# A change to a kernel

A Trainium2 kernel in raw Bass. Each change is traced through the code before it is run; then its result is given, and at the end why.

## The inputs

From the reference program:

~~~python
D_MODEL = 1024
BATCH = 1
SEQ = 128
DEPTH = 2
DEC_BATCH = 1
DEC_SEQ = 512
PAST_LEN = 128
GRID_W = 64
N_MIXERS = 2
N_DA = (DEPTH + 1) // 2
N_ML = DEPTH // 2
DA_HEADS = 8
DA_DK = 64
DA_DV = 2 * DA_DK
DA_QK = DA_HEADS * 2 * DA_DK
DA_V = DA_HEADS * DA_DV
ML_HEADS = 4
ML_DK = D_MODEL // 2 // ML_HEADS
ML_DV = D_MODEL // ML_HEADS
ML_QK = ML_HEADS * ML_DK
ML_V = ML_HEADS * ML_DV
ML_GATES = 2 * 2 * ML_HEADS
ML_IN = 2 * ML_QK + 2 * ML_V + ML_GATES
ML_CHUNK = 64
CONV_W = 3
D_FF = 2816
Q_BLOCK = 128
ROPE_THETA = 10000.0
ALPHA = (2 * DEPTH) ** 0.25
BETA = (8 * DEPTH) ** -0.25
EPS = 1e-5
kernel_name = 'hybrid_diffattn_mlstm_dit_step'
~~~

The reference program's inputs, by name, type and shape:

~~~text
x_prompt: float32 [1, 128, 1024]
x_sample: float32 [1, 512, 1024]
c: float32 [1, 1024]
cache_k: float32 [1, 1, 128, 8, 2, 64]
cache_v: float32 [1, 1, 128, 8, 128]
state_C: float32 [1, 1, 2, 4, 128, 256]
state_n: float32 [1, 1, 2, 4, 128]
state_m: float32 [1, 1, 2, 4]
c_ctx: float32 [1024]
ada_w: float32 [2, 1024, 6144]
ada_b: float32 [2, 6144]
ln_g: float32 [2, 2, 1024]
ln_b: float32 [2, 2, 1024]
da_w_qkv: float32 [1, 1024, 3072]
da_lam: float32 [1, 4, 64]
da_subln: float32 [1, 128]
da_w_o: float32 [1, 1024, 1024]
ml_w_in: float32 [1, 1024, 3088]
ml_conv_w: float32 [1, 3, 1024]
ml_conv_b: float32 [1, 1024]
ml_b_gate: float32 [1, 16]
ml_norm_w: float32 [1, 4, 256]
ml_w_out: float32 [1, 1024, 1024]
ffn_w_up: float32 [2, 1024, 5632]
ffn_conv_w: float32 [2, 3, 5632]
ffn_conv_b: float32 [2, 5632]
ffn_w_down: float32 [2, 2816, 1024]
~~~

## The kernel

This version passes the check below. Parts that the changes do not touch are left out, as marked.

~~~python
import math
from contextlib import ExitStack
import numpy as np
import concourse.bass as bass
from concourse import mybir
F32 = mybir.dt.float32
F32R = mybir.dt.float32r
ALU = mybir.AluOpType
ACT = mybir.ActivationFunctionType
AX = mybir.AxisListType
P = 128
D = 1024
KT = D // P
CTX, LAT = 128, 512
PAST = 128
C0, L0 = 0, CTX
TP = CTX + LAT
# ... lines 18 to 20 left out
WMAX = GH * P
DA_HEADS, DK = 8, 64
# ... lines 23 to 28 left out
QSCALE = DK ** -0.5
# ... lines 30 to 53 left out
V_COND = V_LAM + 4 * DK
# ... lines 55 to 73 left out
PART = {1: ((HALF, TP, 1),), 0: ((C0, L0, 0), (L0, HALF, 1))}
PIECES = ((0, 0, L0, 0, 0), (0, L0, HALF, L0, 1), (1, 0, HALF, HALF, 1))
SPANS = ((C0, C0 + CTX, 0), (L0, L0 + LAT, 1))
def _turn_uses():
    order = []
    for h in range(DA_HEADS):
        if h:
            order.append(("t", 5 * h - 1))
        if h == DA_HEADS - 1:
            order.append(("v", h))
        order += [("t", 5 * h), ("t", 5 * h + 1), ("t", 5 * h + 2), ("t", 5 * h + 3)]
        if h < DA_HEADS - 1:
            order.append(("v", h))
        if h:
            order.append(("r", h - 1))
    order += [("t", 5 * DA_HEADS - 1), ("r", DA_HEADS - 1)]
# ... lines 90 to 95 stand in the diff
    if what == "k":
        return 3 * h if h else 1
    return min(3 * h + 4, 3 * DA_HEADS - 1)
QKV_ORDER = [at for _, at in sorted((_qkv_unit(what, h), 3 * h + c) for h in range(DA_HEADS) for c, what in enumerate("qkv"))]
GROWS = 100
GR = 36
G_MAX, G_E0, G_MIN, G_WS = 0, 5, 10, 15
ABS_ROWS, A_ROWS, MAX_ROWS = 1, 2, 3
def _ml_uses():
    order = [("a", 0), ("a", 1), ("g", 0)]
    for h in range(ML_HEADS):
        if h:
            order.append(("t", 5 * h - 1))
        order += [("k", h), ("t", 5 * h)]
        if h:
            order.append(("c", h - 1))
        order.append(("t", 5 * h + 1))
        if h:
            order.append(("s", h - 1))
        order += [("n", h), ("t", 5 * h + 2), ("t", 5 * h + 3)]
    order += [("t", 5 * ML_HEADS - 1), ("c", ML_HEADS - 1), ("s", ML_HEADS - 1)]
    return {u: n for n, u in enumerate(order)}
# ... lines 118 to 125 left out
ML_ORDER = [at for _, at in sorted((_ml_unit(what, h), 6 * h + c) for h in range(ML_HEADS)
                                   for c, what in enumerate(("q", "k", "v0", "v1", "o0", "o1")))]
GCOL = ((0, 4), (32, 12), (64, 0), (96, 8))
def hybrid_step(nc, a, o):
    ctx = ExitStack()
    with ctx:
        def sb(name, shape, dt=F32, scope=ctx):
            return scope.enter_context(nc.sbuf_tensor(name, shape, dt))
# ... lines 134 to 140 left out
        wraw = [sb(f"wraw{k}", [P, WMAX]) for k in range(2)]
# ... lines 142 to 160 left out
        h32t = sb("h32t", [P, 2, TP])
        h32 = [h32t[:, k, :] for k in range(2)]
# ... lines 163 to 175 left out
            sqj = [sb(f"sqj{k}", [P, TP], F32, s) for k in range(2)]
            with ExitStack() as g:
                wnh = [sb(f"wnh{k}", [P, D], F32R, g) for k in range(2)]
                wnl = [sb(f"wnl{k}", [P, D], F32R, g) for k in range(2)]
            fwr = [sb(f"fwr{k}", [P, 2, 512], F32, s) for k in range(FS)]
            frow = sb("frow", [P, 512], F32, s)
        with ExitStack() as s:
            awr = [sb(f"awr{k}", [P, 2, 512], F32, s) for k in range(5)]
            behind = sb("behind", [P, 9448], F32, s)
            awr += [sb(f"awr{k}", [P, 2, 512], F32, s) for k in range(5, AS)]
            arow = sb("arow", [P, 512], F32, s)
        with ExitStack() as s:
            O32 = sb("O32", [P, KT, TP], F32, s)
# ... lines 189 to 205 stand in the diff
            Ah = sb("Ah", [P, 5, LAT], F32R, s)
            Al = sb("Al", [P, 5, LAT], F32R, s)
            Aph = sb("Aph", [P, CTX], F32R, s)
# ... lines 209 to 218 stand in the diff
            mQl = sb("mQl", [P, TP], F32R, s)
            mKh = sb("mKh", [P, TP + P + 2], F32R, s)
            mKl = sb("mKl", [P, TP + P + 2], F32R, s)
            mVh = sb("mVh", [P, 5, MDV], F32R, s)
            mVl = sb("mVl", [P, 5, MDV], F32R, s)
            mCh = sb("mCh", [P, 2, MDV], F32R, s)
            mCl = sb("mCl", [P, 2, MDV], F32R, s)
            mAh = sb("mAh", [P, 6, 2 * P], F32R, s)
            mAl = sb("mAl", [P, 6, 2 * P], F32R, s)
            mAph = sb("mAph", [P, P], F32R, s)
            mApl = sb("mApl", [P, P], F32R, s)
            with ExitStack() as g:
                wgf = sb("wgf", [P, KT, 16], F32, g)
                wgh = sb("wgh", [P, KT, GROWS], F32R, g)
                wgl = sb("wgl", [P, KT, GROWS], F32R, g)
            mW = sb("mW", [P, 2, LAT], F32, s)
# ... lines 235 to 258 left out
        with ExitStack() as s:
            pj.append(ps("pj1", [P, 2, 512], s))
# ... lines 261 to 272 left out
        with ExitStack() as s:
            psS = ps("psS", [P, 3 * 512], s)
# ... lines 275 to 288 left out
        tile_done = sem("tile_done")
        pj_copied = sem("pj_copied")
# ... lines 291 to 319 left out
        roped, qk_hi, qk_ready, v_hi = (sem(n) for n in ("roped", "qk_hi", "qk_ready", "v_hi"))
# ... lines 321 to 334 left out
        def cols_of(c):
            return slice(c * HALF, (c + 1) * HALF)
# ... lines 337 to 340 left out
        def _(sp):
# ... lines 342 to 345 left out
            def load(src, pair, k, width, first=False):
                if not first:
                    sp.wait_ge(w_lo, 2 * pair + (k - 1 - 2 * away[0]))
                sp.dma_start(wraw[k][:, 0:width], src).then_inc(w_landed[k], 16)
# ... lines 350 to 363 left out
            def load_last():
                for u in range(4 * (NB - NP)):
# ... lines 366 to 369 left out
                    elif u == 3:
                        sp.wait_ge(qk_ready, 2 * DA_HEADS)
# ... lines 372 to 387 left out
            def swap(n, w):
                sp.wait_ge(pj_copied, _qkv_unit("qk"[w], n) + 1)
                sp.wait_ge(roped, 2 * n + w)
                half = DK // 4
                for b in range(P // half):
                    c = b ^ 1
                    sp.dma_start(sx[half * b:half * (b + 1), 0:LAT], h32t[half * c:half * (c + 1), w, L0:L0 + LAT]).then_inc(swapped, 16)
            def load_half(half):
                for u in range(8, 16):
                    if u >= AS:
                        sp.wait_ge(aw_used, u - AS + 1)
                    c = slice(256 * half, 256 * half + 256)
# ... lines 400 to 461 left out
            for v, at in enumerate(ML_ORDER):
# ... lines 463 to 472 left out
            for i, c in enumerate(HALVES):
                for n, j in enumerate(ORDER if i else range(KT)):
# ... lines 475 to 481 left out
        def _(pool):
# ... lines 483 to 485 left out
            def split_run(base, n, width):
                def body(i):
                    for k in range(2):
                        pool.wait_ge(w_hi, 2 * i + (base + k + 1 - 2 * away[0]))
                        nc.gpsimd.tensor_tensor(wlo[k][:, 0:width], wraw[k][:, 0:width],
                                                whi[k][:, 0:width].bitcast(F32), ALU.subtract).then_inc(w_lo, 1)
# ... lines 492 to 504 left out
            def part_lo_split(n):
                pool.wait_ge(part_hi, n + 1)
                nc.gpsimd.tensor_tensor(wlo[0][:, 0:CUT * P], wraw[0][:, 0:CUT * P], whi[0][:, 0:CUT * P].bitcast(F32),
                                        ALU.subtract).then_inc(part_lo, 1)
            def out_split(base, n, width, first):
                for i in range(first, KT):
# ... lines 511 to 513 left out
                    nc.gpsimd.tensor_tensor(wlo[k][:, c0:width], wraw[k][:, c0:width],
                                            whi[k][:, c0:width].bitcast(F32), ALU.subtract).then_inc(w_lo, 1)
# ... lines 516 to 531 left out
            def split_spare(base, k):
                pool.wait_ge(w_hi, base + k + 1 - 2 * away[0])
                nc.gpsimd.tensor_tensor(wnl[k][:, :], wraw[k][:, 0:D], wnh[k][:, :].bitcast(F32), ALU.subtract).then_inc(w_lo, 1)
            def h_lo(n):
                for i, h in enumerate(HALVES):
                    c = cols_of(h)
                    for j in range(KT):
                        pool.wait_ge(hh_hi, KT * (2 * n + i) + j + 1)
                        nc.gpsimd.tensor_tensor(Hl[:, j, c], h32[j % 2][:, c], Hh[:, j, c].bitcast(F32), ALU.subtract).then_inc(hh_lo, 1)
# ... lines 541 to 545 left out
            def split_one(v, width):
                pool.wait_ge(w_hi, v + 1 - 2 * away[0])
                nc.gpsimd.tensor_tensor(wlo[v % 2][:, 0:width], wraw[v % 2][:, 0:width],
                                        whi[v % 2][:, 0:width].bitcast(F32), ALU.subtract).then_inc(w_lo, 1)
# ... lines 550 to 561 left out
            for j in range(KT):
# ... lines 563 to 565 left out
                nc.gpsimd.tensor_tensor(Hl[:, j, :], O32[:, j, :], Hh[:, j, :].bitcast(F32), ALU.subtract).then_inc(o_ready, 1)
# ... lines 567 to 586 left out
            for j in range(KT):
# ... lines 588 to 592 left out
                nc.gpsimd.tensor_tensor(Hl[:, j, :], O32m[:, j, :], Hh[:, j, :].bitcast(F32), ALU.subtract).then_inc(o_ready, 1)
# ... lines 594 to 606 left out
            for j in SIDE:
                x = X[:, j, c]
                nc.gpsimd.tensor_tensor(x, x, ss[:, c], ALU.subtract)
# ... lines 610 to 615 left out
        def _(pe):
            mm = nc.tensor.matmul
            away = [0]
            def tile(pair, k, ks, n_k=KT, src=None, pairs=1, read=None, spare=None, terms=(0, 1, 2), weights=None, halves=(0, 1),
# ... lines 620 to 632 left out
                for j in ks:
                    wh, wl = (w[:, j * P:(j + 1) * P] for w in spare or (whi[k], wlo[k]))
                    for n in terms:
                        w, x = ((wh, hi), (wl, hi), (wh, lo))[n]
                        for c in halves:
                            last = mm(out[:, c, 0:HALF], w, x[:, j, c * HALF:(c + 1) * HALF],
# ... lines 639 to 651 left out
            def block(b, n, out, conds, bufs, landed, used, at, kps=range(4)):
                for kp in kps:
                    u = at + kp
                    pe.wait_ge(landed[u % len(bufs)], 16 * (u // len(bufs) + 1))
                    for r in range(2):
                        g = 32 * ((2 * kp + r) % 4)
                        last = mm(out[g:g + 32, :], conds[:, 2 * kp + r, PAD - 2 * b:PAD - 2 * b + 32], bufs[u % len(bufs)][:, r, :],
# ... lines 659 to 664 left out
            def ada_half(half, units):
                if half:
                    pe.wait_ge(row_copied, 2)
                c = slice(256 * half, 256 * half + 256)
                for u in units:
# ... lines 670 to 674 left out
                    for r in range(2):
                        g = 32 * ((2 * kp + r) % 4)
                        last = mm(prow[1][g:g + 32, c], condp[:, 2 * kp + r, PAD - 2 * b:PAD - 2 * b + 32], awr[u % AS][:, r, c],
# ... lines 678 to 684 left out
            def last_turn():
                pe.wait_ge(lrow_copied, 1)
                for q in range(4):
                    last = mm(lmod[:, q, :], v32[:, L0 + q * P:L0 + (q + 1) * P], pick[:, 0:8], start=True, stop=True)
                last.then_inc(lrow_turned, 1)
            def ada_turn(k):
                pe.wait_ge(row_copied, k + 1)
                at = 4 if k in (1, 2) else 0
                for q in {1: (0, 1), 2: (2, 3)}.get(k, range(4)):
                    last = mm(pmod[k // 3][:, q, at:at + 4], arow[:, q * P:(q + 1) * P], pick[:, 0:4],
# ... lines 695 to 698 left out
            def ffn_turn(half):
                pe.wait_ge(frow_copied, half + 1)
                for q in range(4):
                    last = mm(pfmod[:, q, :], frow[:, q * P:(q + 1) * P], pick[:, :], start=True, stop=True)
                last.then_inc(frow_turned, 1)
            def mean_stats(n, i):
# ... lines 705 to 708 left out
                mm(st_mu[:, c, 0:HALF], mean_w[:, :], sx[:, cols_of(c)], start=True, stop=True).then_inc(mu_done, 1)
            def square_stats(n, i):
                c = HALVES[i]
                pe.wait_ge(ss_half, 2 * n + i + 1)
                mm(st_va[:, c, 0:HALF], mean_w[:, :], ss[:, cols_of(c)], start=True, stop=True).then_inc(va_done, 1)
# ... lines 714 to 726 left out
            def norm_pair(pair, n, behind):
                for i, c in enumerate(HALVES):
# ... lines 729 to 796 left out
            for _ in range(WARM):
                mm(pspare[:, 0, 0:KT * (PAD + 32)], ones[:, :], kept, start=True, stop=True)
            def qkv(v, ks):
                tile(v // 2, v % 2, ks)
            def scores(h, st):
                idx, par, i = 5 * h + st, h % 2, QT[st]
                if idx > 0:
                    pe.wait_ge(exp_ready, idx)
                if idx == 1:
                    pe.wait_ge(mods_ready, 1)
                if i == 4:
                    pe.wait_ge(qk_ready, 2 * h + 2)
                    spans = [(0, C0, C0 + CTX, 0), (640, C0, C0 + CTX, 1)]
                    q0 = C0
                else:
# ... lines 812 to 823 stand in the diff
            def t_wait(use):
                if use > 0:
                    pe.wait_ge(t_free, use)
            def turn(h, st):
                idx = 5 * h + st
                pe.wait_ge(att_ready, idx + 1)
                t_wait(USE["t", idx])
                for c in range(1 if st == 0 else 5):
                    last = nc.tensor.transpose(psT[:, :, :].rearrange("p a b -> p (a b)")[:, c * P:(c + 1) * P],
                                               pr[idx % 2][:, 0, c * P:(c + 1) * P], ident[:, :])
                last.then_inc(t_full, 1)
            def values_ctx(h):
                par = h % 2
                pe.wait_ge(t_free, max(USE["t", 5 * h], USE["v", h]) + 1)
                if h > 0:
                    pe.wait_ge(o_free, 2 * h)
                for n, (v_, t_) in enumerate(((Vh, Aph), (Vh, Apl), (Vl, Aph))):
                    last = mm(psO[:, 0:CTX], v_[par][:, 5, :], t_[:, :], start=(n == 0), stop=(n == 2))
                last.then_inc(o_full, 1)
            def values_lat(h):
                par = h % 2
                pe.wait_ge(t_free, USE["t", 5 * h + 4] + 1)
                pe.wait_ge(o_free, 2 * h + 1)
                for c in range(5):
                    for n, (v_, t_) in enumerate(((Vh, Ah), (Vh, Al), (Vl, Ah))):
                        last = mm(psO[:, :], v_[par][:, c, :], t_[:, c, :], start=(c == 0 and n == 0),
                                  stop=(c == 4 and n == 2))
                last.then_inc(o_full, 1)
            def rms(h):
                pe.wait_ge(osq_ready, h + 1)
                t_wait(USE["r", h])
                for c in range(2):
                    last = mm(psT[:, c, 0:HALF], ones[:, :], ss[:, c * HALF:(c + 1) * HALF], start=True, stop=True)
                last.then_inc(t_full, 1)
            def turn_v(h):
                pe.wait_ge(pj_copied, _qkv_unit("v", h) + 1)
                t_wait(USE["v", h])
                for c in range(5):
                    col = L0 + c * P if c < 4 else C0
# ... lines 863 to 920 left out
            def cross(w):
# ... lines 922 to 925 left out
                mm(crossed_qk[w], cross_w, h32[w][:, L0:L0 + LAT], start=True, stop=True).then_inc(crossed, 1)
# ... lines 927 to 1005 left out
            def gates(j, terms, c):
                for n in terms:
                    x, w = ((Hh, wgh), (Hh, wgl), (Hl, wgh))[n]
                    last = mm(mT[0:GROWS, c, 0:HALF], w[:, j, :], x[:, j, c * HALF:(c + 1) * HALF],
                              start=(j == 0 and n == 0), stop=(j == KT - 1 and n == 2))
                return last
            def rows(h, d):
                pe.wait_ge(gate_steps, A_ROWS)
                m_wait(("a", 2 * h + d))
                r = slice(32 * d, 32 * d + ML_HEADS)
                pick_h = ident[r, 32 * d + h:32 * d + h + 1].to_broadcast([ML_HEADS, P])
                mm(flatT[:, 0:LAT], pick_h, Ar[r, L0:L0 + LAT], start=True, stop=True)
                mm(flatT[:, LAT:LAT + P], pick_h, Ar[r, C0:C0 + CTX], start=True, stop=True).then_inc(mt_full, 1)
            def gate_tables():
                pe.wait_ge(gx_ready, 1)
                m_wait(("g", 0))
                for q, t in enumerate((3, 4, 5)):
                    for i in range(5):
                        c = L0 + i * P if i < 4 else C0
# ... lines 1025 to 1027 left out
            def m_scores(h, st):
# ... lines 1029 to 1033 left out
                q0 = C0 if i == 4 else L0 + i * P
                spans = [(C0, C0 + CTX)] if i == 4 else [(L0, L0 + LAT), (L0 + LAT, L0 + LAT + P + 2)]
                for bank, (k0, k1) in enumerate(spans):
                    for n, (q, kk) in enumerate(((mQh, mKh), (mQh, mKl), (mQl, mKh))):
                        last = mm(mS[:, bank, 0:k1 - k0], q[:, q0:q0 + P], kk[:, k0:k1], start=(n == 0), stop=(n == 2))
# ... lines 1039 to 1045 left out
            def m_turn_v(h, w):
# ... lines 1047 to 1051 left out
                v = (h32 if h else hOt)[w]
                for c in range(5):
                    col = L0 + c * P if c < 4 else C0
                    last = nc.tensor.transpose(flatO[:, c * P:(c + 1) * P], v[:, col:col + P], ident[:, :])
                last.then_inc(mv_full, 1)
            def m_turn_k(h):
                m_wait(("k", h))
                nc.tensor.transpose(flatT[:, 0:P], h32[1][:, C0:C0 + CTX], ident[:, :]).then_inc(mt_full, 1)
            def m_values(h, part):
# ... lines 1061 to 1067 left out
                for w in range(2):
                    dv = slice(w * P, (w + 1) * P)
# ... lines 1070 to 1074 left out
                    for c, (vh, vl, th, tl) in enumerate(terms):
                        for n, (v_, t_) in enumerate(((vh, th), (vh, tl), (vl, th))):
                            last = mm(mO[:, w, 0:P if part == 0 else 2 * P], v_, t_, start=(c == 0 and n == 0),
                                      stop=(c == len(terms) - 1 and n == 2))
                last.then_inc(mo_full, 1)
            def m_states(h):
                pe.wait_ge(mt_free, MUSE["k", h] + 1)
                m_wait(("n", h))
                for d in range(2):
                    last = mm(mT[:, d, 0:MDV + 2], kw[:, d, :], vc[:, :], start=True, stop=True)
                last.then_inc(mt_full, 1)
            def m_mean(h):
                pe.wait_ge(mo_free, 3 * h + 3)
                m_wait(("c", h))
                for c in range(2):
                    for w in range(2):
                        last = mm(mT[:, c, 0:HALF], ones[:, :], hO[:, w, c * HALF:(c + 1) * HALF], start=(w == 0), stop=(w == 1))
                last.then_inc(mt_full, 1)
            def m_square_sum(h):
                pe.wait_ge(msq_ready, h + 1)
                m_wait(("s", h))
                for c in range(2):
                    for w, sq in enumerate((ss[:, c * HALF:(c + 1) * HALF], rs[:, c, :])):
                        last = mm(mT[:, c, 0:HALF], ones[:, :], sq, start=(w == 0), stop=(w == 1))
# ... lines 1099 to 1196 left out
        def _(act):
            fn = nc.scalar.activation
            away = [0]
            def split(pair, k, width=D, guard=True, free=None):
# ... lines 1201 to 1203 left out
                nc.scalar.copy(whi[k][:, 0:width], wraw[k][:, 0:width]).then_inc(w_hi, 1)
            def evac(pair, k, dst, pairs=1, src=None):
                act.wait_ge(tile_done, 2 * pair + k + 1)
                src = pj[k if pairs == 2 else 0] if src is None else src
                nc.scalar.copy(dst.rearrange("p (a b) -> p a b", a=2), src[:, :, 0:HALF]).then_inc(pj_copied, 1)
            def split_spare(base, k):
                act.wait_ge(w_landed[k], 16 * (base // 2 + 1 - away[0]))
                nc.scalar.copy(wnh[k][:, :], wraw[k][:, 0:D]).then_inc(w_hi, 1)
# ... lines 1212 to 1228 left out
            def rstd(n, i):
# ... lines 1230 to 1235 left out
                nc.scalar.copy(st_va[:, c, 0:HALF], rs[:, c, :]).then_inc(rstd_psum, 1)
            def h_tile(n, i, j):
# ... lines 1238 to 1242 left out
                for t0, t1, m in PART[HALVES[i]]:
                    fn(h32[j % 2][:, t0:t1], X[:, j, t0:t1], ACT.Identity, scale=la[:, j, m:m + 1], bias=lb[:, j, m:m + 1])
                act.drain()
                nc.scalar.copy(Hh[:, j, c], h32[j % 2][:, c]).then_inc(hh_hi, 1)
# ... lines 1247 to 1282 left out
            def part_split(base, n):
                act.wait_ge(w_landed[0], 16 * (base // 2 + 2 - away[0]))
                act.wait_ge(part_used, n + 1)
                nc.scalar.copy(whi[0][:, 0:CUT * P], wraw[0][:, 0:CUT * P]).then_inc(part_hi, 1)
            def acc_tiles(base, n, width, parted=False):
                if parted:
                    act.wait_ge(tile_done, base + 1)
                    nc.scalar.copy(whi[0][:, CUT * P:D], wraw[0][:, CUT * P:D]).then_inc(w_hi, 1)
# ... lines 1291 to 1303 left out
            def ffn(layer, base):
                for half in range(2):
# ... lines 1306 to 1312 left out
                    def cast(i):
                        act.wait_ge(prod_ready, cnt + i + 1)
                        g = Gh[:, bass.ds(i, 1), :].rearrange("p a t -> p (a t)") if not isinstance(i, int) else Gh[:, i, :]
                        nc.scalar.copy(g, fpr[:, :]).then_inc(g_hi, 1)
# ... lines 1317 to 1365 left out
            def load_cache(h):
                if h > 0:
                    act.wait_ge(ck_split, h)
                act.dma_start(ckv[:, 0, :], a["cache_kT"][h]).then_inc(ckv_in, 16)
                act.dma_start(ckv[:, 1, :], a["cache_v"][h]).then_inc(ckv_in, 16)
            def exps(h, st):
                idx = 5 * h + st
                act.wait_ge(nmax_ready, idx + 1)
                w = CTX if st == 0 else LAT + PAST
                for m in range(2):
                    last = fn(pr[idx % 2][:, m, 0:w], psS[:, 640 * m:640 * m + w], ACT.Exp, bias=sm[:, 2 + m:3 + m],
                              scale=QSCALE, accum_out=sm[:, 4 + m:5 + m])
                last.then_inc(exp_ready, 1)
            def turned(h, st):
                act.wait_ge(t_full, USE["t", 5 * h + st] + 1)
                if st == 0:
                    nc.scalar.copy(Aph[:, :], psT[:, 0, 0:CTX]).then_inc(at_hi, 1)
                else:
                    i = QT[st]
                    nc.scalar.copy(Ah[:, :, i * P:(i + 1) * P], psT[:, :, :].rearrange("p a b -> p (a b)")[:, 0:5 * P].rearrange(
                        "p (c q) -> p c q", c=5)).then_inc(at_hi, 1)
            def unit_split(v, guard=True):
                split(v // 2, v % 2, guard=guard)
            def copy_q(n):
                if n > 0:
                    act.wait_ge(qk_ready, 2 * n - 1)
                v = _qkv_unit("q", n)
                evac(v // 2, v % 2, h32[0][:, :])
            def copy_kv(n, which, dst):
                if n > 0:
                    act.wait_ge(kv_out[which], 16 * n)
                    if which == 0:
                        act.wait_ge(qk_ready, 2 * n)
                v = _qkv_unit("kv"[which], n)
                evac(v // 2, v % 2, dst[:, :], pairs=2 if v == 1 else 1)
                act.drain()
                o_ = o["cache_kT"] if which == 0 else o["cache_vT"]
# ... lines 1403 to 1416 stand in the diff
                nc.scalar.copy(Vh[h % 2][:, 0:4, :], t[:, 0:4, :])
                nc.scalar.copy(Vh[h % 2][:, 5, :], t[:, 4, :]).then_inc(v_hi, 1)
            def output_hi(src, done, tiles, per=1):
                for j in tiles:
                    act.wait_ge(done, j // per + 1)
                    nc.scalar.copy(Hh[:, j, :], src[:, j, :]).then_inc(h_hi, 1)
            def o_out(h, span, w):
                act.wait_ge(o_full, 2 * h + w + 1)
                nc.scalar.copy(O32[:, h, span[0]:span[1]], psO[:, 0:span[1] - span[0]]).then_inc(o_free, 1)
            def o_square(h):
                act.drain()
                fn(ss[:, :], O32[:, h, :], ACT.Square).then_inc(osq_ready, 1)
            def rms(h):
# ... lines 1430 to 1433 left out
            def head(h):
# ... lines 1435 to 1440 left out
                if prev:
                    o_out(h - 1, (L0, L0 + LAT), 1)
# ... lines 1443 to 1447 left out
                copy_kv(h + 1, 0, h32[1])
# ... lines 1449 to 1464 left out
            def last_head(h):
# ... lines 1466 to 1471 left out
                o_out(h - 1, (L0, L0 + LAT), 1)
# ... lines 1473 to 1491 left out
            copy_kv(0, 0, h32[1])
# ... lines 1493 to 1502 left out
            o_out(DA_HEADS - 1, (L0, L0 + LAT), 1)
# ... lines 1504 to 1512 left out
            for r, c in GCOL:
                last = nc.scalar.copy(wgh[:, :, r:r + 4], wgf[:, :, c:c + 4])
# ... lines 1515 to 1530 left out
            def m_exps(h, st):
# ... lines 1532 to 1540 left out
                for d in range(2):
# ... lines 1542 to 1545 left out
                    if i < 4 and d == 1 and i < 3:
                        fn(mW[:, 1, (i + 1) * P:LAT], decay(1, i * P, 3 * P), ACT.Exp, bias=bias)
                    last = fn(mW[:, d, at:at + P], am[:, d, i * P:(i + 1) * P], ACT.Exp, bias=bias)
                last.then_inc(me_ready, 1)
            def m_ab(h, d):
                act.wait_ge(mt_full, MUSE["a", 2 * h + d] + 1)
                nc.scalar.copy(decay(d, 0, 3 * P), flat[:, d * P:d * P + 3 * P]).then_inc(ab_ready, 1)
            def m_spread(h):
                act.wait_ge(spread_in, 32)
                act.wait_ge(me_ready, 5 * h)
                for d in range(2):
                    r = ML_HEADS * d + h
                    act.dma_start(spread[:, d, 0:LAT], decay_rows[r:r + 1, L0:TP].partition_broadcast(P)).then_inc(spread_in, 16)
                    act.dma_start(spread[:, d, LAT:LAT + P], decay_rows[r:r + 1, C0:L0].partition_broadcast(P)).then_inc(spread_in, 16)
# ... lines 1560 to 1563 left out
            def m_turned(h, st):
                i = QT[st]
                act.wait_ge(mt_full, MUSE["t", 5 * h + st] + 1)
                if i == 4:
                    nc.scalar.copy(mAph[:, :], flat[:, 0:P]).then_inc(mat_hi, 1)
                else:
                    c = (i % 2) * P
                    nc.scalar.copy(mAh[:, :, c:c + P], flat[:, 0:6 * P].rearrange("p (c q) -> p c q", c=6)).then_inc(mat_hi, 1)
            def m_out(h, part):
# ... lines 1573 to 1575 left out
                at, w = (C0, P) if part == 0 else (L0 + (part - 1) * 2 * P, 2 * P)
                nc.scalar.copy(hO[:, :, at:at + w], mO[:, :, 0:w]).then_inc(mo_free, 1)
            def m_silu(h, w):
                act.wait_ge(mconv, 2 * h + w + 1)
                fn(h32[w][:, :], h32[w][:, :], ACT.Silu).then_inc(msilu, 1)
            def m_q_hi(h):
# ... lines 1582 to 1584 left out
                nc.scalar.copy(mQh[:, :], h32[0][:, :]).then_inc(mq_hi, 1)
            def m_k_hi(h):
                n0 = vec[:, V_N0:V_N0 + 2 * ML_HEADS].rearrange("p (d h) -> p d h", d=2)[:, :, h]
                act.wait_ge(msilu, 2 * h + 2)
                nc.scalar.copy(mKh[:, 0:TP], h32[1][:, :])
                nc.scalar.copy(mKh[:, TP + P:TP + P + 2], n0).then_inc(mq_hi, 1)
            def m_v_hi(h, w):
                act.wait_ge(mv_full, 2 * h + w + 1)
                t = mO[:, :, :].rearrange("p a b -> p (a b)")[:, 0:5 * P].rearrange("p (c q) -> p c q", c=5)
                nc.scalar.copy(vc[:, w * P:(w + 1) * P], t[:, 4, :])
                nc.scalar.copy(mVh[:, :, w * P:(w + 1) * P], t).then_inc(mv_hi, 1)
            def m_load_c(h):
                act.dma_start(c0[:, :, :], a["state_C"][:, h]).then_inc(c0_in, 16)
            def m_c_hi(h):
                act.wait_ge(c0_in, 16 * (h + 1))
                nc.scalar.copy(mCh[:, :, :], c0[:, :, :]).then_inc(mc_hi, 1)
            def m_states(h):
                act.wait_ge(mt_full, MUSE["n", h] + 1)
                act.wait_ge(c0_split, h + 1)
                nc.scalar.copy(nst[:, :, h:h + 1], mT[:, :, MDV:MDV + 1])
                nc.scalar.copy(cst[:, :, :], mT[:, :, 0:MDV]).then_inc(mt_free, 1)
# ... lines 1606 to 1626 left out
            def m_head(h):
                prev, last = h > 0, h + 1 == ML_HEADS
                def early(w):
                    if last:
                        mevac(f"o{w}", h, h32[w][:, :])
# ... lines 1632 to 1634 left out
                if prev:
                    act.wait_ge(mk_ready, h + 1)
                    mevac("v0", h, h32[0][:, :], src=mO)
# ... lines 1638 to 1641 left out
                    mevac("v1", h, h32[1][:, :])
# ... lines 1643 to 1698 left out
            def gate_exps():
                act.wait_ge(gate_steps, MAX_ROWS)
                m0 = gm0[0:GR, :]
                fn(gr[4][:, L0:TP], gr[3][:, L0:TP], ACT.Exp, scale=-1.0, bias=m0)
                fn(gr[4][:, 0:L0], gr[3][:, 0:L0], ACT.Exp, scale=-1.0)
# ... lines 1704 to 1726 left out
            for w in range(2):
                act.wait_ge(mlast_done, w + 1)
                nc.scalar.copy(Hh[:, KT - 2 + w, :], O32m[:, KT - 2 + w, :]).then_inc(h_hi, 1)
# ... lines 1730 to 1735 left out
        def _(dve):
# ... lines 1737 to 1749 left out
            def copy_rows(k):
# ... lines 1751 to 1753 left out
                c = {1: slice(0, 256), 2: slice(256, 512)}.get(k, slice(0, 512))
                nc.vector.tensor_copy(arow[:, c], prow[1 if k in (1, 2) else 0][:, c]).then_inc(row_copied, 1)
            def first_mods(k):
                copy_rows(k)
                dve.wait_ge(row_turned, k + 1)
                t = slice(*FIRST[k])
                sd, q = FIRST[k][0] // 4, slice(FIRST[k][0] % 4, (FIRST[k][1] - 1) % 4 + 1)
# ... lines 1761 to 1765 left out
            def copy_last():
                dve.wait_ge(lw_used, 4 * (NB - NP))
                nc.vector.tensor_copy(v32[:, L0:L0 + LAT], lrow).then_inc(lrow_copied, 1)
# ... lines 1769 to 1782 left out
            def build_full(j):
# ... lines 1784 to 1786 left out
                for t0, t1, m in SPANS:
                    ts(h32[j % 2][:, t0:t1], X[:, j, t0:t1], la[:, j, m:m + 1], lb[:, j, m:m + 1], ALU.mult, ALU.add)
                dve.drain()
            def build_lo(j):
                dve.wait_ge(h_hi, j + 1)
                tt(Hl[:, j, :], h32[j % 2][:, :], Hh[:, j, :].bitcast(F32), ALU.subtract).then_inc(h_ready, 1)
# ... lines 1793 to 1812 left out
            def split_away(layer, k):
# ... lines 1814 to 1816 left out
                tt(wcl[k][:, :], wcr[k][:, :], wch[k][:, :].bitcast(F32), ALU.subtract).then_inc(wc_lo, 1)
# ... lines 1818 to 1843 left out
            def layer_norm(n, base, gate, third=None):
# ... lines 1845 to 1875 left out
                def centre(j, i):
                    c = HALVES[i]
                    x = X[:, j, cols_of(c)]
                    tt(x, x, st_mu[:, c, 0:HALF], ALU.subtract)
# ... lines 1880 to 1939 left out
                if third is not None:
# ... lines 1941 to 1943 left out
                    ts(whi[k][:, 0:D], wraw[k][:, 0:D], 1.0, None, ALU.mult).then_inc(w_hi, 1)
                    dve.drain()
                    tt(wlo[k][:, 0:D], wraw[k][:, 0:D], whi[k][:, 0:D].bitcast(F32), ALU.subtract).then_inc(w_lo, 1)
            def conv(c, f, tap, bias):
                ts(c[:, :], f[:, :], tap[1], bias, ALU.mult, ALU.add)
                dve.drain()
                for t0, t1 in ((C0, L0), (L0, TP)):
                    stt(out=c[:, t0 + 1:t1], in0=f[:, t0:t1 - 1], scalar=tap[0], in1=c[:, t0 + 1:t1], op0=ALU.mult, op1=ALU.add)
                dve.drain()
                for t0, t1 in ((C0, L0), (L0, TP)):
                    last = stt(out=c[:, t0:t1 - 1], in0=f[:, t0 + 1:t1], scalar=tap[2], in1=c[:, t0:t1 - 1], op0=ALU.mult, op1=ALU.add)
                return last
            def ffn(layer, base):
                for half in range(2):
# ... lines 1958 to 1970 left out
                    def low(i):
# ... lines 1972 to 1974 left out
                        tt(gl, fpr[:, :], gh.bitcast(F32), ALU.subtract).then_inc(g_ready, 1)
# ... lines 1976 to 2010 left out
            for n, (first, end) in enumerate(FIRST):
# ... lines 2012 to 2015 left out
            lv = vec[:, V_LAM:V_LAM + 4 * DK].rearrange("p (a b) -> p a b", a=4)
            tt(lamp[:, :, :], lv[:, 0:4:2, :], lv[:, 1:4:2, :], ALU.mult)
            dve.drain()
            nc.vector.tensor_reduce(lam[:, 0:2], lamp[:, :, :], AX.X, ALU.add).then_inc(lam_prod, 1)
            ts(lam[:, 6:7], vec[:, V_SUB:V_SUB + 1], 1.0 - LAM_INIT, None, ALU.mult)
            dve.wait_ge(lam_exp, 1)
            stt(out=lam[:, 4:5], in0=lam[:, 3:4], scalar=-LAM_INIT, in1=lam[:, 2:3], op0=ALU.add, op1=ALU.subtract)
            dve.drain()
            def nmax(h, st):
                dve.wait_ge(sc_done, 5 * h + st + 1)
                w = CTX if st == 0 else LAT + PAST
                s_ = psS[:, 0:2 * (LAT + PAST)].rearrange("p (m k) -> p m k", m=2)[:, :, 0:w]
# ... lines 2028 to 2030 left out
            def combine(h, st):
                idx = 5 * h + st
                w = CTX if st == 0 else LAT + PAST
# ... lines 2034 to 2042 left out
            def turned(h, st):
                dve.wait_ge(at_hi, 5 * h + st + 1)
                if st == 0:
                    tt(Apl[:, :], psT[:, 0, 0:CTX], Aph[:, :].bitcast(F32), ALU.subtract).then_inc(t_free, 1)
                else:
                    i = QT[st]
                    t = psT[:, :, :].rearrange("p a b -> p (a b)")[:, 0:5 * P].rearrange("p (c q) -> p c q", c=5)
                    tt(Al[:, :, i * P:(i + 1) * P], t, Ah[:, :, i * P:(i + 1) * P].bitcast(F32), ALU.subtract).then_inc(t_free, 1)
            def rotate(which, n):
                w = "qk".index(which)
                other, there = sx[:, 0:LAT], sx[:, 0:LAT]
                if n:
                    dve.wait_ge(swapped, 16 * 8 * (2 * n + w - 1))
                else:
                    dve.wait_ge(crossed, w + 1)
                    other, there = ss[:, 0:LAT], crossed_qk[w]
                tt(other, there, rope[:, 1, :], ALU.mult)
                x = h32[w][:, L0:L0 + LAT]
                tt(x, x, rope[:, 0, :], ALU.mult)
                dve.drain()
                tt(x, x, other, ALU.add).then_inc(roped, 1)
# ... lines 2064 to 2078 stand in the diff
                t = psT[:, :, :].rearrange("p a b -> p (a b)")[:, 0:5 * P].rearrange("p (c q) -> p c q", c=5)
                tt(Vl[par][:, 0:4, :], t[:, 0:4, :], Vh[par][:, 0:4, :].bitcast(F32), ALU.subtract)
                tt(Vl[par][:, 5, :], t[:, 4, :], Vh[par][:, 5, :].bitcast(F32), ALU.subtract).then_inc(t_free, 1)
            def normalise(h):
                dve.wait_ge(rms_ready, h + 1)
                stt(out=O32[:, h, :], in0=O32[:, h, :], scalar=lam[:, 6:7], in1=rs[:, :, :].rearrange("p a b -> p (a b)"),
                    op0=ALU.mult, op1=ALU.mult).then_inc(onorm, 1)
            def head(h):
                if h > 0:
                    combine(h - 1, 4)
                nmax(h, 0)
                if h > 1:
                    normalise(h - 2)
                if h > 0:
# ... lines 2093 to 2131 left out
            ts(whi[0][:, 0:D], wraw[0][:, 0:D], 1.0, None, ALU.mult).then_inc(w_hi, 1)
# ... lines 2133 to 2176 left out
            for r, c in GCOL:
                last = tt(wgl[:, :, r:r + 4], wgf[:, :, c:c + 4], wgh[:, :, r:r + 4].bitcast(F32), ALU.subtract)
# ... lines 2179 to 2187 left out
            lat, ctx_ = slice(L0, L0 + LAT), slice(C0, C0 + CTX)
            lat_rev, ctx_rev = slice(L0 + LAT - 1, L0 - 1, -1), slice(C0 + CTX - 1, None, -1)
            back = slice(32, GR)
            def gate_rows():
# ... lines 2192 to 2196 left out
                stt(out=gr[0], in0=gr[0], scalar=0.0, in1=gr[2], op0=ALU.min, op1=ALU.subtract)
# ... lines 2198 to 2207 left out
                tt(Ar[0:GR, :], gr[1], b, ALU.subtract).then_inc(gate_steps, 1)
# ... lines 2209 to 2217 left out
                for d, c in ((0, C0 + CTX - 1), (1, C0)):
                    r = slice(32 * d, 32 * d + 4)
# ... lines 2220 to 2239 left out
            def m_combine(h, st):
# ... lines 2241 to 2243 left out
                w = [(0, P), (0, P)] if i == 4 else [(0, (i + 1) * P), (i * P, LAT)]
# ... lines 2245 to 2264 left out
                if i < 4:
# ... lines 2266 to 2269 left out
                    if i < 3:
                        ts(mA[:, (i + 1) * P:LAT], mW[:, 1, (i + 1) * P:LAT], mdn[:, 7:8], None, ALU.mult)
# ... lines 2272 to 2276 left out
            def m_turned(h, st):
                i = QT[st]
                dve.wait_ge(mat_hi, 5 * h + st + 1)
                if i == 4:
                    tt(mApl[:, :], flat[:, 0:P], mAph[:, :].bitcast(F32), ALU.subtract).then_inc(mt_free, 1)
                else:
                    c = (i % 2) * P
                    tt(mAl[:, :, c:c + P], flat[:, 0:6 * P].rearrange("p (c q) -> p c q", c=6),
                       mAh[:, :, c:c + P].bitcast(F32), ALU.subtract).then_inc(mt_free, 1)
            def m_conv(h, w):
# ... lines 2287 to 2291 left out
                c = h32[w]
                tap = [col(V_MCW + KT * t + 4 * w + h) for t in range(3)]
                conv(c, sx, tap, col(V_MCB + 4 * w + h)).then_inc(mconv, 1)
            def m_q_lo(h):
                dve.wait_ge(mq_hi, 2 * h + 1)
                tt(mQl[:, :], h32[0][:, :], mQh[:, :].bitcast(F32), ALU.subtract)
            def m_k_lo(h):
                n0 = vec[:, V_N0:V_N0 + 2 * ML_HEADS].rearrange("p (d h) -> p d h", d=2)[:, :, h]
                dve.wait_ge(mq_hi, 2 * h + 2)
                tt(mKl[:, TP + P:TP + P + 2], n0, mKh[:, TP + P:TP + P + 2].bitcast(F32), ALU.subtract)
                tt(mKl[:, 0:TP], h32[1][:, :], mKh[:, 0:TP].bitcast(F32), ALU.subtract).then_inc(mk_ready, 1)
            def m_v_lo(h, w):
                dve.wait_ge(mv_hi, 2 * h + w + 1)
                t = mO[:, :, :].rearrange("p a b -> p (a b)")[:, 0:5 * P].rearrange("p (c q) -> p c q", c=5)
                tt(mVl[:, :, w * P:(w + 1) * P], t, mVh[:, :, w * P:(w + 1) * P].bitcast(F32), ALU.subtract).then_inc(mv_lo, 1)
            def m_c_lo(h):
                dve.wait_ge(mc_hi, h + 1)
                tt(mCl[:, :, :], c0[:, :, :], mCh[:, :, :].bitcast(F32), ALU.subtract).then_inc(c0_split, 1)
# ... lines 2310 to 2320 left out
            def last_centre(h):
                dve.wait_ge(mt_full, MUSE["c", h] + 1)
                for w, done in enumerate((mlast_centred, mt_free)):
# ... lines 2324 to 2404 left out
def _rope_tables():
    nf = DK // 4
    inv = (np.float32(10000.0) ** (-np.arange(nf, dtype=np.float32) / np.float32(nf))).astype(np.float32)
    tok = np.arange(LAT)
    pos = np.stack([tok // GRID_W, tok % GRID_W]).astype(np.float32)
    t = np.zeros((P, 2, LAT), np.float32)
    for p in range(P):
        d = p % DK
# ... lines 2413 to 2416 left out
def _matrices():
# ... lines 2418 to 2420 left out
    m[i, 1, i ^ (DK // 4)] = 1.0
# ... lines 2422 to 2428 left out
def _layout(x):
# ... lines 2430 to 2432 left out
    xT[:, :, L0:L0 + LAT] = feat(x["x_sample"][0])
# ... lines 2434 to 2467 left out
def kernel(**inputs):
# ... lines 2469 to 2477 left out
    return (np.ascontiguousarray(y[None, C0:C0 + CTX]), np.ascontiguousarray(y[None, L0:L0 + LAT]),
            np.ascontiguousarray(r["out_cache_kT"].transpose(2, 0, 1)).reshape(1, 1, CTX, DA_HEADS, 2, DK),
            np.ascontiguousarray(r["out_cache_vT"].transpose(2, 0, 1)).reshape(1, 1, CTX, DA_HEADS, 2 * DK),
            r["out_state_C"].reshape(1, 1, 2, ML_HEADS, MDK, MDV), np.ascontiguousarray(r["out_state_n"].T).reshape(1, 1, 2, ML_HEADS, MDK),
            r["out_state_m"].reshape(1, 1, 2, ML_HEADS))
~~~

## The check

Each version is built for the chip and then run in the instruction-level simulator with its race detector on. The run must end, and the outputs must be finite and agree with the reference within bounds. A version can fail by a data race, a semaphore race, a deadlock, NaN or inf, wrong values, a read of memory that it has not written, or a refusal by the build. The simulator fills memory that was never written with NaN and refuses most reads of bytes that still belong to an earlier tile.

## Change 1, to the kernel above

~~~diff
--- before.py
+++ after.py
@@ -90,6 +90,8 @@
     return {u: n for n, u in enumerate(order)}
 USE = _turn_uses()
 QT = (4, 0, 1, 2, 3)
+OWN = (slice(0, DK), slice(DK, 2 * DK))
+OTHER = OWN[::-1]
 def _qkv_unit(what, h):
     if what == "q":
         return 3 * h - 1 if h else 0
@@ -189,17 +191,17 @@
             v32 = sb("v32", [P, TP], F32, s)
             KW = TP + PAST
             KW = TP + PAST
-            Qh, Ql, Kh, Kl = ([] for _ in range(4))
+            Qd, Ks = [], []
             with ExitStack() as g:
                 lwq = sb("lwq", [P, 2, 512], F32, g)
             for k in range(2):
-                Qh.append(sb(f"Qh{k}", [P, TP], F32R, s))
-                Ql.append(sb(f"Ql{k}", [P, TP], F32R, s))
+                Qd.append([sb(f"Qd{k}{m}", [P, TP], F32R, s) for m in range(2)])
+                if k == 0:
+                    Ql = sb("Ql", [P, TP], F32R, s)
             with ExitStack() as g:
                 lwk = sb("lwk", [P, 2, 512], F32, g)
             for k in range(2):
-                Kh.append(sb(f"Kh{k}", [P, KW], F32R, s))
-                Kl.append(sb(f"Kl{k}", [P, KW], F32R, s))
+                Ks.append([sb(f"Ks{k}{m}", [P, KW], F32R, s) for m in range(2)])
             Vh = [sb(f"Vh{k}", [P, 6, P], F32R, s) for k in range(2)]
             Vl = [sb(f"Vl{k}", [P, 6, P], F32R, s) for k in range(2)]
             pr = [sb(f"pr{k}", [P, 2, LAT + PAST], F32, s) for k in range(2)]
@@ -209,10 +211,10 @@
             Apl = sb("Apl", [P, CTX], F32R, s)
             rope = sb("rope", [P, 2, LAT], F32, s)
             lwr = [t[:, :, :] for t in (rope, lwq, lwk, lwh)] + [wraw[0][:, 0:1024].rearrange("p (a n) -> p a n", a=2)]
-            ckv = sb("ckv", [P, 2, P], F32, s)
+            ckv = wraw[1][:, D:D + 2 * P].rearrange("p (a k) -> p a k", a=2)
             sm = sb("sm", [P, 16], F32, s)
             lam = sb("lam", [P, 8], F32, s)
-            lamp = sb("lamp", [P, 2, DK], F32, s)
+            lamp = wraw[0][:, D:D + 2 * DK].rearrange("p (a k) -> p a k", a=2)
         with ExitStack() as s:
             O32m = sb("O32m", [P, KT, TP], F32, s)
             mQh = sb("mQh", [P, TP], F32R, s)
@@ -812,12 +814,11 @@
                     spans = [(512, L0 + 512, KW, 0), (0, L0, L0 + 512, 0), (1024, L0 + 384, KW, 1), (640, L0, L0 + 384, 1)]
                     q0 = L0 + i * P
                 for at, k0, k1, m in spans:
-                    r = slice(DK * m, DK * (m + 1))
                     if i < 4 and at == 640:
                         pe.wait_ge(sc_part, 4 * h + i + 1)
-                    for n, (q, kk) in enumerate(((Qh, Kh), (Qh, Kl), (Ql, Kh))):
-                        last = mm(psS[:, at:at + k1 - k0], q[par][r, q0:q0 + P], kk[par][r, k0:k1],
-                                  start=(n == 0), stop=(n == 2))
+                    mm(psS[:, at:at + k1 - k0], Qd[par][m][:, q0:q0 + P], Ks[par][m][:, k0:k1], start=True, stop=False)
+                    last = mm(psS[:, at:at + k1 - k0], Ql[OWN[m], q0:q0 + P], Ks[par][m][OWN[m], k0:k1],
+                              start=False, stop=True)
                     if i < 4 and at == 512:
                         last.then_inc(sc_part, 1)
                 last.then_inc(sc_done, 1)
@@ -1403,14 +1404,21 @@
                 act.dma_start(o_[n], dst[:, C0:C0 + CTX]).then_inc(kv_out[which], 16)
             def q_hi(n):
                 act.wait_ge(roped, 2 * n + 1)
-                nc.scalar.copy(Qh[n % 2][:, :], h32[0][:, :]).then_inc(qk_hi, 1)
+                for m in range(2):
+                    last = nc.scalar.copy(Qd[n % 2][m][OWN[m], :], h32[0][OWN[m], :])
+                last.then_inc(qk_hi, 1)
+                for m in range(2):
+                    nc.scalar.copy(Qd[n % 2][m][OTHER[m], :], h32[0][OWN[m], :])
             def cache_hi(n):
                 act.wait_ge(ckv_in, 32 * (n + 1))
-                nc.scalar.copy(Kh[n % 2][:, L0 + LAT:KW], ckv[:, 0, :])
+                for m in range(2):
+                    nc.scalar.copy(Ks[n % 2][m][OWN[m], L0 + LAT:KW], ckv[OWN[m], 0, :])
                 nc.scalar.copy(Vh[n % 2][:, 4, :], ckv[:, 1, :]).then_inc(ckc_hi, 1)
             def k_hi(n):
                 act.wait_ge(roped, 2 * n + 2)
-                nc.scalar.copy(Kh[n % 2][:, 0:L0 + LAT], h32[1][:, 0:L0 + LAT]).then_inc(qk_hi, 1)
+                for m in range(2):
+                    last = nc.scalar.copy(Ks[n % 2][m][OWN[m], 0:L0 + LAT], h32[1][OWN[m], 0:L0 + LAT])
+                last.then_inc(qk_hi, 1)
             def values_hi(h):
                 act.wait_ge(t_full, USE["v", h] + 1)
                 t = psT[:, :, :].rearrange("p a b -> p (a b)")[:, 0:5 * P].rearrange("p (c q) -> p c q", c=5)
@@ -2064,15 +2072,22 @@
                 dve.drain()
             def q_lo(n):
                 dve.wait_ge(qk_hi, 2 * n + 1)
-                tt(Ql[n % 2][:, :], h32[0][:, :], Qh[n % 2][:, :].bitcast(F32), ALU.subtract).then_inc(qk_ready, 1)
+                for m in range(2):
+                    r = OWN[m]
+                    last = tt(Ql[r, :], h32[0][r, :], Qd[n % 2][m][r, :].bitcast(F32), ALU.subtract)
+                last.then_inc(qk_ready, 1)
             def k_lo(n):
                 par = n % 2
                 dve.wait_ge(ckc_hi, n + 1)
-                tt(Kl[par][:, L0 + LAT:KW], ckv[:, 0, :], Kh[par][:, L0 + LAT:KW].bitcast(F32), ALU.subtract)
+                for m in range(2):
+                    k_, r = Ks[par][m], OWN[m]
+                    tt(k_[OTHER[m], L0 + LAT:KW], ckv[r, 0, :], k_[r, L0 + LAT:KW].bitcast(F32), ALU.subtract)
                 tt(Vl[par][:, 4, :], ckv[:, 1, :], Vh[par][:, 4, :].bitcast(F32), ALU.subtract).then_inc(ck_split, 1)
                 dve.wait_ge(qk_hi, 2 * n + 2)
-                tt(Kl[par][:, 0:L0 + LAT], h32[1][:, 0:L0 + LAT], Kh[par][:, 0:L0 + LAT].bitcast(F32),
-                   ALU.subtract).then_inc(qk_ready, 1)
+                for m in range(2):
+                    k_, r = Ks[par][m], OWN[m]
+                    last = tt(k_[OTHER[m], 0:L0 + LAT], h32[1][r, 0:L0 + LAT], k_[r, 0:L0 + LAT].bitcast(F32), ALU.subtract)
+                last.then_inc(qk_ready, 1)
             def values_lo(n):
                 par = n % 2
                 dve.wait_ge(v_hi, n + 1)
~~~

### Trace

1. Hunks, in order.
- Constants: adds `OWN` (partitions 0-63, 64-127) and `OTHER`, its reverse.
- Allocations: `Qh, Ql, Kh, Kl` (two each) become `Qd[par][m]` (four of [P, TP]), a single `Ql`, and `Ks[par][m]` (four of [P, KW]). `lwq` and `lwk` overlay the starts of `Qd` and `Ks`.
- `ckv` becomes columns 1024-1279 of `wraw[1]`; `lamp` becomes columns 1024-1151 of `wraw[0]`.
- PE `scores`: three K=64 matmuls per span become one K=128 and one K=64, into `psS`; `sc_part` and `sc_done` stay.
- ACT `q_hi`, `cache_hi`, `k_hi`: half-partition copies, some moving between halves; `qk_hi` and `ckc_hi` counts stay.
- DVE `q_lo`, `k_lo`: half-partition subtractions; `qk_ready` and `ck_split` counts stay.

2. Arithmetic. For m=0, `Qd[par][0]` holds rounded q of map 0 in rows 0-63 (`OWN`) and again in rows 64-127 (`OTHER`). `Ks[par][0]` holds rounded k in rows 0-63 and the remainder in rows 64-127, from `tt(k_[OTHER[m], ...], ... ALU.subtract)`. One K=128 product therefore gives Qh·Kh + Qh·Kl. The second matmul, with `OWN[m]` rows, adds Ql·Kh. For m=1 the halves swap, and the sum over rows does not care. These are the old three terms, with start on the first matmul and stop on the second.

3. Are all bytes written before a full-height read? `Qd` gets both halves over all 640 columns. `Ks` `OWN` gets 640-767 in `cache_hi` and 0-639 in `k_hi`; `OTHER` gets the same two ranges in `k_lo`. The spans read 0-127 for context and 128-767 for latent. Nothing unwritten is read.

4. The `OTHER` copies of `q_hi` come after `last.then_inc(qk_hi, 1)`. Can PE read them early? PE waits `qk_ready, 2 * h + 2` at the head's first tile. The 2h+2nd increment is from `k_lo(h)`, after `dve.wait_ge(qk_hi, 2 * n + 2)`, an increment on the last copy of `k_hi(h)`. For h=0 that is 2, for h=3 it is 8, for h=7 it is 16. The wait counts need q before k on ACT, so the late copies precede `k_hi`; the Trainium skill's page on the PSUM buffer calls the ScalarE queue strict FIFO. The late copies are covered by the k increment.

5. Can `h32[0]` change under those late copies? The next writer is `copy_q(n+1)`, an ACT copy behind them in the same queue. DVE's `rotate` writes it only after `swapped`, whose DMAs wait for `pj_copied` of that q unit, again an ACT increment behind the late copies. The `load_last` unit that waits for `qk_ready` 16 is also behind `k_hi(7)`. No open path here.

6. Operand legality. Each new ACT copy spans 64 partitions and starts at 0 or 64. In `k_lo` both inputs start at `r`, only the output is in the other half. The VectorE page's hang condition concerns two SBUF inputs in different quadrants; here 0/0 or 64/64. The rules stated there put no requirement that output and input starts match. F32R outputs come from ACT and DVE writes as before.

7. PSUM row tiles. Could a K=64 write and a write from another row tile meet in one bank? Latent spans: 512 (bank 1, m=0), 0 (bank 0, m=0), 1024 (bank 2, m=1), 640 (bank 1, m=1). Bank 1 gets the row-0 tile and later the row-64 tile. `pe.wait_ge(sc_part, 4 * h + i + 1)` still stands before 640 and the increment is on `last`, the K=64 matmul of 512: counts 1 for h=0 i=0, 4 for i=3, 32 at the end. Within one span the K=128 matmul occupies every row group, so the following K=64 one shares rows with it rather than being a disjoint row tile. Context spans use banks 0 and 1.

8. `ckv` in `wraw[1]`. Width needed is 1280 columns. `WMAX = GH * P`, with `GH` left out; D_FF/2 is 1408 = 11·128, which fits if GH is 11. During attention the printed splits use width D, columns 0-1023, so columns 1024-1279 are free. Refill: `act.wait_ge(ck_split, h)`, incremented on the last DVE read of `ckv`, after both `OTHER` subtractions, and itself after `ckc_hi`. Wider FFN tiles come after the output projection, which needs all heads. `lamp` at 1024-1151 is beside `lwr`'s 0-1023 of `wraw[0]`, disjoint, and is consumed at once by the reduce.

9. Overlays. `lwq` is 4096 bytes; `Qd[0][0]` and `Qd[0][1]` are 5120, both even-head buffers, as `Qh0/Ql0` were. `lwk` is inside `Ks[0]` (6144 bytes), also even heads. `Ql`, needed by head 7, lies beyond `lwq`.

10. `behind` is unchanged although the layout moved. `awr[5]` starts at 20480 + 37792 = 58272. Before, O32, v32, Q, K, Vh and Vl ended at 57856, so it began inside `pr[0]`. Now `Vl[1]` spans 57344-60416 and is overlapped. Is `Vl[1]` written early? Its first write is `k_lo(1)`, after head 0's k tile in the qk order, whereas the early cache writes of head 0 touch `Ks[0]`, `Vh[0]` and `Vl[0]`, which end at 57344. The old `pr[0]`, written by `exps(0, 0)`, was even earlier than `k_lo(1)` is likely to be, and QKV tiles need the modulated input that these buffers feed. `rope` moves up, from 89600 to 92160, away from `awr`. The exact order of the early units is left out.

11. Space. Growth is 2560 bytes for Q, minus 1024 (`ckv`) and 512 (`lamp`): 1024 net in this scope. The whole total cannot be formed.

12. `Ql` has one copy now. Does `q_lo(h+1)` overwrite it while `scores(h, 4)` reads it? `q_lo` waits only for `qk_hi, 2 * n + 1`, which says nothing of PE. The order must come from DVE having passed `nmax(h, 4)`, which waits `sc_done` 5h+5. `k_lo(h+1)` must be before `nmax(h+1, 0)`, so `q_lo(h+1)` is in head h's body, where `nmax(h, 4)` also stands. Which is first is in left-out lines. If `nmax(h, 4)` is first, `sc_done` closes it; if `nmax(h, 3)` is the last before it, the write races. Keeping `Qd` doubled, written by ACT earlier, while only the DVE-written remainder is single, fits the first order, but does not prove it.

13. Weighing. No printed line shows a failure. The riskiest access is the single `Ql` write in `q_lo(h+1)` against PE's last tile of head h; it closes through `dve.wait_ge(sc_done, 5 * h + st + 1)` provided `nmax(h, 4)` precedes it. Second is the shifted `awr` overlay, closed by dataflow. The forecast is a pass, with a data race on `Ql` as the main alternative.

Verdict before the run: it passes the check (chance of passing: 71 in 100).

### Result

The version failed with a data race.

~~~text
RaceCondition: Single-core race (core 0)
WRITE(h32t) without proper synchronization with prior op READ(h32t) which is Activation instruction #29, but this WRITE is only synchronized with Activation instructions through #28.
Prior Instruction I-11493 : ACT TensorCopy out=[dt.float32r@Qd00_set+40960:[[640, 64], [1, 640]]] in=[dt.float32@h32t_set:[[1280, 64], [1, 640]]] 
Current Instruction I-11504 : ACT TensorCopy wait:S[tile_done]>=3 out=[dt.float32@h32t_set:[[1280, 128], [1, 640]]] in=[dt.float32@pj0_set:[[1024, 128], [512, 2], [1, 320]]]  update:S[pj_copied]++1
~~~

## Trying a fix

The later write is `copy_q(1)`: its evac into `h32[0]` waits `tile_done` 3, as q unit 2 does. The prior read is Activation #29. Its output offset 40960 is 64 rows of 640 in `Qd00`, so it is the first `OTHER` copy of `q_hi(0)`. The evac's wait `qk_ready` 1 comes through `q_lo(0)` from `qk_hi` 1, which rides on #28, the last `OWN` copy. #29 and the copy after it follow that increment, so no count covers them. Step 5 relied on queue order, which the check does not accept. The line at fault is `last.then_inc(qk_hi, 1)` standing before the second loop. The increment must follow all four reads; moving it reuses the existing chain and adds no wait. `k_hi` and `cache_hi` already increment on their final copy.

~~~diff
--- before.py
+++ after.py
@@ -1407,7 +1407,7 @@
                 for m in range(2):
                     last = nc.scalar.copy(Qd[n % 2][m][OWN[m], :], h32[0][OWN[m], :])
+                for m in range(2):
+                    last = nc.scalar.copy(Qd[n % 2][m][OTHER[m], :], h32[0][OWN[m], :])
                 last.then_inc(qk_hi, 1)
-                for m in range(2):
-                    nc.scalar.copy(Qd[n % 2][m][OTHER[m], :], h32[0][OWN[m], :])
             def cache_hi(n):
                 act.wait_ge(ckv_in, 32 * (n + 1))
~~~

`qk_hi` now completes after all four reads of `h32[0]`, so `q_lo` and then `qk_ready` carry them to `copy_q(n+1)`. Counts and space stay the same, and no wait stands between the copies, so no deadlock arises. The first race may have hidden another: the single `Ql`, rewritten by `q_lo(h+1)`, is safe if `sc_done` of head h was seen first, which left-out lines decide. A pass is likelier than not. Chance of passing: 77 in 100.

The patched version passed the check.

The run confirms that `qk_hi` after the fourth copy closes the race; nothing was run on a chip. The patch cures the fault and gives up overlap of `q_lo` with the late copies. "no count covers them" is too wide: `qk_hi` 2, raised by `k_hi(0)`, covers them, but the wait for `qk_ready` 1 in `copy_q(1)` does not ask for it. "must follow" is too strong: an `act.drain()` after the late copies, of the kind in `h_tile`, is another way, untried. No race on `Ql` was reported.

## Why change 1 failed

The deciding rule comes from the message: an ACT write needs synchronization with an earlier ACT read of the same bytes. Waits between instructions of one engine are often required, because the pipelines are deep. Before the change, the single full-height copy into `Qh` carried the increment, so the wait in `copy_q` covered that read. Whether a chip would be harmed is unclear (not run): the Trainium skill's PSUM page calls the ScalarE queue strict FIFO, but a strict queue alone does not show that a read has finished.

The trace in hindsight. Step 5 asked the right question and closed it wrongly: "an ACT copy behind them in the same queue". It never evaluated `act.wait_ge(qk_ready, 2 * n - 1)`, although that wait is printed. Step 13's "No printed line shows a failure" falls with it, and its ranking of risky accesses left this write out. The printed `act.drain()` calls in `h_tile` and `o_square` stand between an ACT write and a later ACT read; they hinted, without proving it for a write after a read, that ACT order alone was not being relied on.

Step 4 reached a sound result for PE, because the wait there counts the later increment of `k_hi`. Step 12's "which says nothing of PE" is too strong: for n > 0, `qk_hi` 2n+1 follows, through `roped`, `swapped` and `pj_copied`, the `tile_done` of that q unit. So `nmax(h, 4)` need not be the only source of the order; whether that tile comes after `scores(h, 4)` on PE is in left-out lines. The doubt about `Ql` was left open; the patched version keeps that code unchanged and the checker reported nothing there.

To carry over. When a change adds reads of a buffer after the instruction that carries the increment, recount the threshold of the wait before that buffer's next write, even where both are on ScalarE, and see whether it, another wait or a drain covers the added reads.
